# A change to a kernel

A Trainium2 kernel in raw Bass. Each change is traced through the code before it is run; then its result is given, and at the end why.

## The inputs

From the reference program:

~~~python
D_MODEL = 1024
BATCH = 1
SEQ = 512
DEPTH = 1
D_MIX = D_MODEL
HGRN_W = D_MIX // 2
CONV_W = D_MIX - HGRN_W
HGRN_HEADS = 4
HGRN_DV = HGRN_W // HGRN_HEADS
HGRN_DK = 128
HGRN_F = HGRN_HEADS * HGRN_DK
CONV_GROUPS = 8
CONV_K = 3
CHUNK = 64
MEM_LEN = 256
MEM_HEADS = 4
MEM_HD = D_MODEL // MEM_HEADS
D_FF = int(math.ceil(8 * D_MODEL / 3 / 256) * 256)
EPS = 1e-6
IN_COLS = 3 * HGRN_F // HGRN_F * 0 + HGRN_F + HGRN_F + HGRN_W + HGRN_W + 3 * CONV_W
MOBA_HEADS = 8
MOBA_HEAD_DIM = 64
MOBA_BLOCK = 256
MOBA_TOPK = 3
MOBA_Q_CHUNK = 16
MOBA_WIDTH = MOBA_HEADS * MOBA_HEAD_DIM
DIFF_HEADS = 4
DIFF_HEAD_DIM = 64
DIFF_Q_BLOCK = 128
DIFF_WIDTH = DIFF_HEADS * 2 * DIFF_HEAD_DIM
N_BRANCHES = 2
IN_COLS_2 = 3 * MOBA_WIDTH + 3 * DIFF_WIDTH + N_BRANCHES * D_MODEL
D_FF_2 = -(-8 * D_MODEL // (3 * 256)) * 256
NORM_EPS = 1e-6
SUBLN_EPS = 1e-5
ALIBI_MAX_BIAS = 8.0
NEG = -1e30
_drawn_inputs = setup_inputs
def setup_inputs(seed=0):
    out = dict(first_inputs(seed))
    for name, value in second_inputs(seed + 1).items():
        if name != "x":
            out[name + "_2"] = value
    return out
def setup_inputs(seed=0):
    import zlib
    import numpy as np
    out = dict(_drawn_inputs(seed))
    spreads = {}
    factors = {'ffn1_norm': 3.141,
     'lb_param': 8.0,
     'hgrn_out_norm': 5.346,
     'xattn_norm': 8.0,
     'mem_norm': 8.0,
     'ffn2_norm': 5.593,
     'lam_q1_2': 4.186,
     'lam_k1_2': 3.546}
    for name, (base, spread) in spreads.items():
        noise = np.random.default_rng([zlib.crc32(name.encode()), seed]).standard_normal(out[name].shape)
        drawn = base * np.exp(spread * noise) if base else spread * noise
        out[name] = __import__('jax').numpy.asarray(drawn.astype(out[name].dtype))
    for name, factor in factors.items():
        out[name] = (out[name] * factor).astype(out[name].dtype)
    return out
~~~

## The kernel

This version passes the check below. Parts that the changes do not touch are left out, as marked.

~~~python
import math
from contextlib import ExitStack
import concourse.bass as bass
from concourse import mybir
F32 = mybir.dt.float32
F32R = mybir.dt.float32r
I32 = mybir.dt.int32
ACT = mybir.ActivationFunctionType
ALU = mybir.AluOpType
AX_X = mybir.AxisListType.X
P = 128
T = 512
D = 1024
C = D // P
TT = T // P
MEM = 256
FF = 2816
FC = FF // P
HEADS = 4
# ... lines 20 to 27 left out
W = 2048
# ... lines 29 to 35 left out
GATE_UNITS, DOWN_UNITS = FC, FC // 2
FFN_UNITS = GATE_UNITS + DOWN_UNITS
# ... lines 38 to 43 stand in the diff
U_OUT1 = U_K + SQUARE_UNITS
U_ATT = U_OUT1 + SQUARE_UNITS
U_O = U_ATT + ATT_UNITS
U_FFN2 = U_O + SQUARE_UNITS
U_MIX2 = U_FFN2 + FFN_UNITS
U_BRANCH = U_MIX2 + MIX2_UNITS
U_OUT2 = U_BRANCH + BRANCH_UNITS
U_FFN3 = U_OUT2 + SQUARE_UNITS
# ... lines 52 to 58 stand in the diff
STREAMS = [(0 if g == S_FFN1 else 2 if g == S_FINAL else 1) for g in range(7)]
SUMS_BEFORE = [sum(STREAMS[:g]) for g in range(7)]
# ... lines 61 to 71 left out
def two_blocks(nc, a, out):
    with ExitStack() as ctx:
        def sem(name):
            return ctx.enter_context(nc.semaphore(name))
# ... lines 76 to 84 left out
        whi = [sb(f"w_hi{s}", [P, W], F32R) for s in range(2)]
        wlo = [sb(f"w_lo{s}", [P, W], F32R) for s in range(2)]
# ... lines 87 to 89 left out
        nhi = sb("n_hi", [P, C, T], F32R)
        nlo = sb("n_lo", [P, C, T], F32R)
# ... lines 92 to 100 left out
        rstd = sb("rstd", [P, T], F32)
# ... lines 102 to 104 left out
        small = sb("small", [P, 80], F32)
# ... lines 106 to 110 left out
        KB = 1024
# ... lines 112 to 122 left out
        hv = at("hgrn_v", [P, TT, T], F32, arena + 24 * KB)
# ... lines 124 to 126 left out
        mnhi = at("mem_hi", [P, C, MEM], F32R, arena + 57 * KB)
        mnlo = at("mem_lo", [P, C, MEM], F32R, arena + 65 * KB)
# ... lines 129 to 140 left out
        vmh = at("mem_v_hi", [P, 2, D], F32R, arena + 8 * KB)
        vml = at("mem_v_lo", [P, 2, D], F32R, arena)
        qx = at("att_q", [P, C, T], F32, arena + 24 * KB)
# ... lines 144 to 149 left out
        mq = at("moba_q", [P, HEADS, T], F32, arena + 16 * KB)
        dq = at("diff_q", [P, HEADS, T], F32, arena + 24 * KB)
        dk = at("diff_k", [P, HEADS, T], F32, arena + 32 * KB)
        dv = at("diff_v", [P, TT, T], F32, arena + 40 * KB)
        mk = at("moba_k", [P, HEADS, T], F32, arena + 48 * KB)
        kdh = at("map_kk_hi", [P, T], F32R, arena + 92 * KB)
        qst = at("map_q_hi_lo", [P, T], F32R, arena + 94 * KB)
        mv = at("moba_v", [P, TT, T], F32, arena + 56 * KB)
# ... lines 158 to 175 left out
        GG, RTOK, PG, XSQ = 48, 56, 64, 72
        bank = [ctx.enter_context(nc.psum_tensor(f"bank{b}", [P, 512], F32)) for b in range(8)]
        w_loaded = [sem("w_loaded0"), sem("w_loaded1")]
        w_hi_ready, w_lo_ready = sem("w_hi_ready"), sem("w_lo_ready")
        unit_done = sem("unit_done")
# ... lines 181 to 198 left out
        m1_act, m1_dve, m1_fn = sem("m1_act"), sem("m1_dve"), sem("m1_fn")
# ... lines 200 to 210 left out
        tx_done, ptx_ready, ax_done, ax_read, ax_hi, ax_ready = sem("tx_done"), sem("ptx_ready"), sem("ax_done"), sem("ax_read"), sem("ax_hi"), sem("ax_ready")
        qx_scaled, qx_hi, km_hi, km_ready = sem("qx_scaled"), sem("qx_hi"), sem("km_hi"), sem("km_ready")
# ... lines 213 to 218 stand in the diff
        map_inv, map_norm, map_turned, map_pt = sem("map_inv"), sem("map_norm"), sem("map_turned"), sem("map_pt")
# ... lines 220 to 226 left out
        def k_major(w):
            return w.rearrange("(k p) n -> p k n", p=P)
        def pairs(t, L, which):
            return t.rearrange("p (n two l) -> p n two l", two=2, l=L)[:, :, which, :]
        def m1_emptied(v):
# ... lines 232 to 245 stand in the diff
            return [(first + n, c) for n, c in enumerate(order)]
        @block.sync
        def _(sp):
            def slot_free(par, half):
                sp.wait_ge(w_lo_ready, 2 * half + par - 1)
            def load(par, pieces):
                for (lo, hi, form), src in pieces:
                    dst = raw[par][:, lo:hi].rearrange("p (k n) -> p k n", k=form)
                    sp.dma_start(dst, src).then_inc(w_loaded[par], 16)
            def load_square(u, w, k0, c0):
                if u >= 2:
# ... lines 257 to 262 stand in the diff
                if m >= 2:
                    sp.wait_ge(map_scores, 4 * (m - 1))
                for dst, src in ((kdup, mk if m < 8 else dk), (qdup, mq if m < 8 else dq)):
                    for half in range(2):
                        sp.dma_start(dst[m % 2][64 * half:64 * half + 64, :], src[rows, c, :]).then_inc(pair_loaded[m % 2], 16)
            def load_ffn(base, gate, up, down):
                g, p_, d = k_major(gate), k_major(up), k_major(down)
                def gate_up(par, half, n, free):
                    if free:
                        slot_free(par, half)
                    cols = bass.ds(n * P, P)
# ... lines 274 to 295 left out
            for half in range(2):
                cols = slice(D // 2 * half, D // 2 * half + D // 2)
                if half:
                    sp.wait_ge(x_loaded[0][1], 16)
                for i in range(TT):
                    if i == TT - 1 and half == 0:
                        load_first(half, 0)
                    sp.dma_start(x_tok[:, i, cols], xv[:, i, cols]).then_inc(x_loaded[half][i], 16)
                if half:
                    load_first(half, 0)
# ... lines 306 to 312 stand in the diff
            for j in range(SQUARE_UNITS):
                load_square(U_K + j, a["w_kv_mem"][0], 0, 256 * j)
            for j in range(SQUARE_UNITS):
                load_square(U_OUT1 + j, a["w_out"][0], 0, 256 * j)
            for p, (what, h) in enumerate(ATT_ORDER):
# ... lines 318 to 329 stand in the diff
                        sp.dma_start(lamv[:, n, :], a[name].to_broadcast([P, 64])).then_inc(lam_loaded, 16)
# ... lines 331 to 345 left out
            for n in range(2 * TT):
                i, cols = n // 2, slice(T * (n % 2), T * (n % 2) + T)
# ... lines 348 to 416 left out
        def _(pe):
# ... lines 418 to 423 left out
            def dense_released(u, pair, xh, xl):
                unit_split(u)
                s = u % 2
                for m in range(2):
                    for k in range(C):
                        w0 = k * 256 + m * P
# ... lines 430 to 433 left out
            def dense(u, pair, xh, xl, wait_x=None, width=T, hooks=None, order=range(C), released=0):
                unit_split(u)
                s = u % 2
                for n, k in enumerate(order):
                    if wait_x is not None:
                        wait_x(k)
                    for m in range(2):
                        w0 = k * 256 + m * P
                        mm = products(bank[pair + m][:, 0:width], whi[s][:, w0:w0 + P], wlo[s][:, w0:w0 + P],
                                      xh[:, k, :], xl[:, k, :], n == 0, n == C - 1)
                    if n == C - 1:
                        mm.then_inc(unit_done, 1)
                    elif n < released:
# ... lines 447 to 468 stand in the diff
                else:
                    pe.wait_ge(sq_added, add_count(g, C - 1, w))
                pe.matmul(bank[b][:, :], ones[:, :], (sumsq, rstd)[w][:, :], start=True, stop=True).then_inc(sq_summed, 1)
# ... lines 472 to 481 left out
            def after_norm(index):
                return lambda k: pe.wait_ge(n_ready, C * index + k + 1)
            def ffn_products(f, base, index, sums, tokens=False):
                h0 = FC * f
                def gate_up(u, j, par, jj, first, hooks=None):
# ... lines 487 to 489 left out
                    for k in range(C):
                        if first and jj == 0:
                            pe.wait_ge(n_ready, C * index + k + 1)
                        for g in range(2):
                            w0 = (g * C + k) * P
# ... lines 495 to 642 left out
            def hgrn_first(h):
# ... lines 644 to 649 left out
                for j in range(TT):
                    for m in range(4):
                        t0 = slice(P * j + 32 * m, P * j + 32 * m + 32)
                        mm = pe.matmul(bank[4][32 * m:32 * m + 32, 32 * j:32 * j + 32], hk[:, h, t0], hq[:, h, t0],
                                       start=True, stop=True)
                mm.then_inc(diag_done, 1)
                hgrn_level(h, 0)
# ... lines 657 to 663 stand in the diff
                mm.then_inc(o_done, 1)
# ... lines 665 to 667 left out
            def hgrn_hooks(v):
                def then(what, *args):
                    return lambda: what(*args)
                hooks = {}
# ... lines 672 to 684 left out
                for h in range(HEADS):
                    if v == 7 + 2 * h:
                        before = hooks.get(7)
                        hooks[7] = (lambda h, before: lambda: (before() if before else None, hgrn_out(h)))(h, before)
                return hooks
            for v in range(MIX1_UNITS + SQUARE_UNITS):
                u, pair = U_MIX1 + v, 2 * (v % 2)
# ... lines 692 to 699 stand in the diff
                    if v == MIX1_UNITS:
                        pe.wait_ge(mem_ready, 1)
                    dense(u, pair, mnhi, mnlo, width=MEM, hooks=hooks)
# ... lines 703 to 731 left out
            def att_scores(h):
# ... lines 733 to 735 left out
                for i in range(TT):
                    for c in range(2):
                        t0 = slice(i * P, (i + 1) * P)
# ... lines 739 to 743 left out
            def att_turn(h):
# ... lines 745 to 751 left out
                        mm = pe.transpose(bank[6 + m][:, i * P:(i + 1) * P], px[:, i, m * P:(m + 1) * P], ident[:, :])
# ... lines 753 to 759 stand in the diff
                        mm = products(bank[6 + c][:, :], vmh[:, m, w0], vml[:, m, w0], pth[:, m, :], ptl[:, m, :],
                                      m == 0, m == 1)
                    mm.then_inc(ax_done, 1)
            scores, turn, output = att_scores, att_turn, att_out
            att_hooks = [{}, {7: (scores, 0)}, {}, {0: (scores, 1), 3: (turn, 0)}, {2: (output, 0)},
                         {1: (turn, 1), 3: (output, 1), 4: (scores, 2)}, {1: (turn, 2), 3: (scores, 3)},
                         {2: (output, 2)}, {1: (turn, 3), 3: (output, 3)}]
# ... lines 767 to 784 stand in the diff
                    dense(U_O + j, 2 * (j % 2), nhi, nlo, (lambda k: pe.wait_ge(ax_ready, k + 1)) if j == 0 else None,
                          hooks=call(att_hooks[ATT_UNITS]) if j == 0 else None)
                else:
                    dense_released(U_O + j, 2 * (j % 2), nhi, nlo)
            ffn_products(1, U_FFN2, N_FFN2, S_FFN2)
            def map_qk(m, part):
# ... lines 791 to 800 left out
                for i in ((3,), (2, 0), (1,))[part]:
                    b = bank[4 + part]
                    col = 384 if i == 0 else 0
                    out_, t0, s0 = b[:, col:col + P * (i + 1)], slice(i * P, (i + 1) * P), slice(0, P * (i + 1))
# ... lines 805 to 820 left out
            def map_out(m):
# ... lines 822 to 828 stand in the diff
                    else:
                        h = (m - 8) // 2
                        lhs, rows = dv[:, j, P * h:P * h + P], slice(0, P)
# ... lines 832 to 847 left out
            def map_hooks(v):
                if v < 4:
                    return {1: {3: sum_both}, 2: {5: turn_both}}.get(v)
                hooks = {}
                m, o = v - 4, v - 5
                if 0 <= m < MAPS:
                    for part in range(3):
                        hooks[part] = (lambda m, part: lambda: map_qk(m, part))(m, part)
                if has_out(o):
                    for r in range(3):
                        hooks[3 + r] = (lambda o, r: lambda: map_turn(o, r))(o, r)
                    hooks[7] = (lambda o: lambda: map_out(o))(o)
                if has_out(v - 6) and v - 6 >= 8:
                    scores = hooks.get(2)
                    hooks[2] = (lambda scores, h: lambda: (scores() if scores else None, map_sum(h)))(scores, (v - 6 - 9) // 2)
                return hooks
# ... lines 864 to 871 stand in the diff
            for j in range(BRANCH_UNITS):
                u = U_BRANCH + j
                hooks = map_hooks(MIX2_UNITS + j)
# ... lines 875 to 877 left out
                for m in range(4):
# ... lines 879 to 882 left out
                    for k in range(4):
                        if j % 2 == 0 and m == 0:
                            pe.wait_ge(y2_ready, 2 * j + k + 1)
                        w0 = k * 512 + m * P
# ... lines 887 to 890 left out
                        part = (4 * m + k) // 2
# ... lines 892 to 910 left out
        def _(act):
# ... lines 912 to 916 left out
            def split_unit(u):
                if u < UNITS:
                    split(u % 2, u // 2, first=(u < 2))
# ... lines 920 to 1036 left out
            def hgrn_decays(h, levels):
                for l in levels:
                    g, L = LEVELS * h + l, 1 << l
                    if l == 0:
                        act.wait_ge(logf_ready, h + 1)
                    act.wait_ge(sums_ready, 17 * h + 1 + 2 * l)
                    if g >= 2:
                        act.wait_ge(qk_used, g - 1)
                    act.activation(pairs(qk[g % 2][:, :], L, 1), pairs(hf[:, h, :], L, 1), ACT.Exp).then_inc(decay_ready, 1)
                    act.activation(pairs(qk[g % 2][:, :], L, 0), pairs(hsuf[:, :], L, 0), ACT.Exp).then_inc(decay_ready, 1)
            def far_scores(h):
# ... lines 1048 to 1052 left out
                tile = pt[:, :].rearrange("p (j c) -> p j c", c=640)
                act.copy(tile[0:64, :, 64:128], bank[6][0:64, 0:256].rearrange("p (j c) -> p j c", j=TT)).then_inc(scores_act, 1)
# ... lines 1055 to 1062 stand in the diff
                    src = bank[pair + b][:, :]
                    ch = 2 * (v % 2) + b
                    if v < 4 or v in (6, 7):
                        if v < 4:
# ... lines 1067 to 1076 stand in the diff
                        act.copy(kmh[:, 2 * (v - 14) + b, :], bank[pair + b][:, 0:MEM]).then_inc(km_hi, 1)
# ... lines 1078 to 1081 left out
                if v == 2:
                    act.wait_ge(rstd_turned, 1)
                    act.copy(small[:, RTOK:RTOK + TT], bank[7][:, 0:TT]).then_inc(rtok_ready, 1)
# ... lines 1085 to 1101 left out
                for h in range(HEADS):
                    if v == 7 + 2 * h:
# ... lines 1104 to 1106 left out
                        act.copy(osb[:, :], bank[7][:, :]).then_inc(o_copied, 1)
                        act.activation(osq[:, :], bank[7][:, :], ACT.Square).then_inc(o_copied, 1)
                for h in range(HEADS):
# ... lines 1110 to 1116 stand in the diff
                    if v == 7 + 2 * h:
                        act.wait_ge(o_summed, h + 1)
                        act.activation(orstd[:, :], bank[6][:, :], ACT.Ln, scale=1.0 / P, bias=EPS).then_inc(o_rstd, 1)
                        act.wait_ge(o_rstd, 2 * h + 1)
                        act.activation(orstd[:, :], orstd[:, :], ACT.Exp, scale=-0.5).then_inc(o_rstd, 1)
# ... lines 1122 to 1128 left out
                for n, c in y1_order(v):
# ... lines 1130 to 1133 left out
                    src = hq[:, c, :] if c < 4 else cv[:, c - 4, :]
# ... lines 1135 to 1140 left out
            def att_exp(h):
                for i in range(TT):
                    if i % 2 == 0:
                        act.wait_ge(mx_ready, 2 * h + i // 2 + 1)
                    if i == 0 and h:
                        act.wait_ge(tx_done, h)
                    act.activation(px[:, i, :], bank[4 + i // 2][:, (i % 2) * MEM:(i % 2) * MEM + MEM], ACT.Exp,
                                   bias=small[:, 32 + i:33 + i], accum_out=small[:, 36 + i:37 + i]).then_inc(px_ready, 1)
            def att_pt(h):
                act.wait_ge(tx_done, h + 1)
                if h:
                    act.wait_ge(ax_done, 2 * h)
# ... lines 1153 to 1161 stand in the diff
                    act.copy(qxh[:, c, :], qx[:, c, :]).then_inc(qx_hi, 1)
            def att_keep(h):
                for c in range(2):
                    act.wait_ge(ax_done, 2 * h + c + 1)
                    act.copy(qx[:, 2 * h + c, :], bank[6 + c][:, :]).then_inc(ax_read, 1)
            def att_hi(c, source):
                act.copy(nhi[:, c, :], source).then_inc(ax_hi, 1)
            for p, (what, h) in enumerate(ATT_ORDER):
                if what == "v":
                    att_values(h, p)
                elif p not in (1, 5):
                    att_queries(h)
                if p in (3, 4, 7):
                    att_pt({3: 0, 4: 1, 7: 3}[p])
                split_unit(U_ATT + p + 2)
                if p in (1, 5):
                    att_queries(h)
                if p == 1:
                    att_exp(0)
                if p == 3:
                    att_keep(0)
                    att_exp(1)
                elif p == 4:
                    att_keep(1)
                    att_exp(2)
                elif p == 5:
                    att_pt(2)
                    act.wait_ge(unit_done, U_ATT + 6)
                    for c in range(4):
                        att_hi(c, qx[:, c, :])
                elif p == 7:
                    for c in (6, 7):
                        act.wait_ge(ax_done, c + 1)
                        att_hi(c, bank[c][:, :])
                elif p == 6:
                    att_exp(3)
                    for c in (4, 5):
                        act.wait_ge(ax_done, c + 1)
                        att_hi(c, bank[2 + c][:, :])
            for j in range(SQUARE_UNITS):
                if j < 3:
                    split_unit(U_O + j + 2)
            feed(N_FFN2, X_ATT, "ffn2_norm", S_FFN2, U_FFN2 + 1, released=1, last_unit=U_FFN2 - 1)
            split_unit(U_FFN2 + 2)
# ... lines 1206 to 1208 left out
            for c in range(C):
                act.wait_ge(x_ready, C * X_FFN2 + c + 1)
                act.activation(nhi[:, c, :], x[:, c, :], ACT.Copy, scale=small[:, GG + c:GG + c + 1]).then_inc(n_hi_ready, 1)
# ... lines 1212 to 1218 left out
            act.activation(sumsq[:, :], bank[6][:, :], ACT.Ln, scale=1.0 / D, bias=EPS).then_inc(ln_done, 1)
            act.wait_ge(ln_done, R_FINAL + 1)
            act.activation(sumsq[:, :], sumsq[:, :], ACT.Exp, scale=-0.5).then_inc(rstd_ready, 1)
            act.wait_ge(final_steps, 2)
# ... lines 1223 to 1228 stand in the diff
                    w = P * (i + 1)
# ... lines 1230 to 1266 left out
            def y2_hi_part(c):
                act.copy(nhi[:, c, :], (mq[:, c, :] if c < 4 else dq[:, c - 4, :])).then_inc(y2_hi, 1)
            for v in range(MIX2_UNITS + 2):
                if has_out(v - 5):
                    map_y(v - 5)
                if v:
                    split_unit(U_MIX2 + v + 2)
# ... lines 1274 to 1284 stand in the diff
                            act.activation(g_, g_, ACT.Tanh, scale=0.5).then_inc(m2_tanh, 1)
                    if v == 3:
                        act.wait_ge(lam_steps, 2)
                        act.activation(small[:, LEXP:LEXP + 2], small[:, LSUM:LSUM + 2], ACT.Exp).then_inc(lam_exp, 1)
                    if v == 2:
                        act.wait_ge(rstd_turned, 2)
                        act.copy(small[:, RTOK:RTOK + TT], bank[5][:, 0:TT]).then_inc(rtok_ready, 1)
# ... lines 1292 to 1299 stand in the diff
                    act.wait_ge(ya_copied, 8)
# ... lines 1301 to 1354 left out
        def _(dve):
# ... lines 1356 to 1358 left out
            def split_unit(u):
                if u < UNITS:
                    split(u % 2, u // 2)
# ... lines 1362 to 1490 left out
            def near_scores(h):
# ... lines 1492 to 1507 left out
                for m in range(4):
                    r = slice(32 * m, 32 * m + 32)
                    dve.tensor_copy(tile[r, :, 32 * m:32 * m + 32], s32[r, :, :]).then_inc(scores_dve, 1)
                for m in range(2):
                    r = slice(64 * m, 64 * m + 32)
                    dve.tensor_copy(tile[r, :, 64 * m + 32:64 * m + 64],
# ... lines 1514 to 1520 stand in the diff
                        dve.wait_ge(km_hi, c + 1)
                        dve.tensor_tensor(kml[:, c, :], bank[pair + b][:, 0:MEM], kmh[:, c, :].bitcast(F32),
                                          ALU.subtract).then_inc(km_ready, 1)
                if v < 4 or v in (6, 7):
                    dve.wait_ge(rstd_ready, R_MIX1 + 1)
                    dve.wait_ge(unit_done, u + 1)
# ... lines 1527 to 1532 stand in the diff
                    for h in (2 * v, 2 * v + 1):
                        dve.wait_ge(m1_fn, h + 1)
                        dve.tensor_scalar(hq[:, h, :], hq[:, h, :], 128.0 ** -0.5, None, ALU.mult).then_inc(q_scaled, 1)
                if v in (2, 3):
                    for h in (2 * (v - 2), 2 * (v - 2) + 1):
                        dve.wait_ge(m1_fn, 4 + h + 1)
                        dve.tensor_scalar(hf[:, h, :], hf[:, h, :], small[:, OMLB + h:OMLB + h + 1],
                                          small[:, LB + h:LB + h + 1], ALU.mult, ALU.add).then_inc(f_steps, 1)
# ... lines 1541 to 1616 left out
            def att_lo(c, source):
                dve.wait_ge(ax_hi, c + 1)
                return dve.tensor_tensor(nlo[:, c, :], source, nhi[:, c, :].bitcast(F32), ALU.subtract).then_inc(ax_ready, 1)
            def att_pt_lo(h):
                for m in range(2):
                    dve.wait_ge(ptx_hi, 2 * h + m + 1)
                    dve.tensor_tensor(ptl[:, m, :], bank[6 + m][:, :], pth[:, m, :].bitcast(F32), ALU.subtract).then_inc(ptx_ready, 1)
            def att_queries_lo(h):
                for c in (2 * h, 2 * h + 1):
                    dve.wait_ge(qx_hi, c + 1)
                    dve.tensor_tensor(qxl[:, c, :], qx[:, c, :], qxh[:, c, :].bitcast(F32), ALU.subtract).then_inc(qx_ready, 1)
            for p, (what, h) in enumerate(ATT_ORDER):
                if p == 6:
                    att_max(3)
                if what == "q":
                    if p == 0:
# ... lines 1633 to 1647 stand in the diff
                split_unit(U_ATT + p + 2)
                if p == 1:
                    att_max(0)
# ... lines 1651 to 1655 left out
                if head is not None:
                    if p != 6:
                        att_max(head)
                    att_norm(head)
                if p == 5:
                    for c in range(4):
                        att_lo(c, qx[:, c, :])
                if p in (6, 7):
                    for c in range(2 * p - 8, 2 * p - 6):
                        att_lo(c, bank[6 + c % 2][:, :])
            add_square(U_O, 1, N_FFN2, "ffn2_norm")
            split_unit(U_FFN2 + 1)
            ffn_steps(1, U_FFN2, R_FFN2)
            add_down(1, U_FFN2, N_MIX2, lambda c: small[:, GG + c:GG + c + 1])
            split_unit(U_MIX2 + 1)
            for c in range(1, C):
# ... lines 1672 to 1674 left out
                dve.tensor_tensor(rstd[:, :], rstd[:, :], sq[n % 2][:, :], ALU.add).then_inc(sq_added, 1)
# ... lines 1676 to 1758 left out
            def merged_lo(c):
                dve.wait_ge(br_hi, c + 1)
                dve.tensor_tensor(mlo[:, c, :], tmp[c % 2][:, :], mhi[:, c, :].bitcast(F32), ALU.subtract).then_inc(br_ready, 1)
            def y2_lo_part(c):
                dve.wait_ge(y2_hi, c + 1)
# ... lines 1764 to 1785 stand in the diff
                    map_softmax(MAPS - 1)
                    split_unit(U_MIX2 + v + 2)
# ... lines 1788 to 1875 left out
~~~

## The check

Each version is built for the chip and then run in the instruction-level simulator with its race detector on. The run must end, and the outputs must be finite and agree with the reference within bounds. A version can fail by a data race, a semaphore race, a deadlock, NaN or inf, wrong values, a read of memory that it has not written, or a refusal by the build. The simulator fills memory that was never written with NaN and refuses most reads of bytes that still belong to an earlier tile.

## Change 1, to the kernel above

~~~diff
--- before.py
+++ after.py
@@ -38,6 +38,7 @@
 MIX1_UNITS, SQUARE_UNITS, MIX2_UNITS, BRANCH_UNITS = 14, 4, 20, 4
 ATT_ORDER = (("q", 0), ("q", 1), ("v", 0), ("v", 1), ("q", 2), ("q", 3), ("v", 2), ("v", 3))
 ATT_UNITS = len(ATT_ORDER)
+ATT_BANK = (0, 2, 0, 0, 2, 0, 2, 2)
 U_FFN1 = 0
 U_MIX1 = U_FFN1 + FFN_UNITS
 U_K = U_MIX1 + MIX1_UNITS
@@ -52,7 +53,8 @@
 UNITS = U_FFN3 + FFN_UNITS
 ZQ, ZF, ZI, ZG, ZB, ZC, ZU = range(0, 3584, 512)
 MIX1_COLS = [z + 256 * j for z in (ZQ, ZF, ZI, ZG, ZC, ZU, ZB) for j in range(2)]
-MIX2_COLS = [256 * j for j in (0, 2, 1, 3, 4, 5, 6, 8, 7, 9)] + [256 * j for j in range(10, MIX2_UNITS)]
+MIX2_COLS = [256 * j for j in (0, 2, 4, 5, 1, 3, 6, 8, 7, 9)] + [256 * j for j in range(10, MIX2_UNITS)]
+MIX1_VALUES, MIX2_VALUES = (4, 5), (2, 3, 10, 11)
 X_LOAD, X_FFN1, X_MIX1, X_ATT, X_FFN2, X_FINAL, X_MIX2 = range(7)
 N_FFN1, N_MIX1, N_ATT, N_FFN2, N_MIX2, N_FFN3 = range(6)
 S_FFN1, S_MIX1, S_ATT, S_FFN2, S_FINAL, S_POST2, S_FFN3 = range(7)
@@ -213,6 +215,7 @@
         vm_hi, vm_ready, ptx_hi = sem("vm_hi"), sem("vm_ready"), sem("ptx_hi")
         pair_loaded = [sem("pair_loaded0"), sem("pair_loaded1")]
         pair_hi, pair_ready = sem("pair_hi"), sem("pair_ready")
+        v_done = sem("v_done")
         m2_act, m2_dve, m2_tanh = sem("m2_act"), sem("m2_dve"), sem("m2_tanh")
         lam_steps, lam_exp, bias_ready = sem("lam_steps"), sem("lam_exp"), sem("bias_ready")
         map_scores, map_max, map_neg, map_exp = sem("map_scores"), sem("map_max"), sem("map_neg"), sem("map_exp")
@@ -232,14 +235,15 @@
             if v < 4:
                 return m1_dve, 2 * v + 2
             if v < 6:
-                return m1_act, 4 * (v - 3)
+                return m1_act, 2 * (v - 3)
             if v < MIX1_UNITS:
                 return m1_dve, 8 + 2 * (v - 5)
             return km_ready, 2 * (v - MIX1_UNITS + 1)
         def m2_emptied(v):
-            if v in (4, 5, 10, 11):
-                return m2_act, 4 * (v - 3 if v < 6 else v - 7)
-            return m2_dve, 2 * (v + 1 - 2 * (v > 5) - 2 * (v > 11))
+            if v in MIX2_VALUES:
+                return m2_act, 2 * (v - 1 if v < 4 else v - 7)
+            return m2_dve, 2 * (v + 1 - 2 * (v > 3) - 2 * (v > 11))
+        VALUES_BEFORE = {"mix1": 0, "att0": 3, "att1": 4, "moba": 5, "diff": 8}
         def y1_order(v):
             order = {14: (4, 5, 6), 15: (7, 0), 16: (1, 2), 17: (3,)}.get(v, ())
             first = {14: 0, 15: 3, 16: 5, 17: 7}.get(v, 0)
@@ -257,6 +261,10 @@
                     slot_free(u % 2, u // 2)
                 v = k_major(w)[:, k0:k0 + C, c0:c0 + 256]
                 load(u % 2, [((0, W // 2, 4), v[:, 0:4]), ((W // 2, W, 4), v[:, 4:8])])
+            def load_values(u, w, part, c0):
+                slot_free(u % 2, u // 2)
+                v = k_major(w)[:, 4 * part:4 * part + 4, c0:c0 + 512]
+                load(u % 2, [((0, W // 2, 2), v[:, 0:2]), ((W // 2, W, 2), v[:, 2:4])])
             def load_pair(m):
                 c, rows = (m % 8) // 2, slice(64 * (m % 2), 64 * (m % 2) + 64)
                 sp.wait_ge(m2_dve, 4 + 4 * (c // 2) + (8 if m >= 8 else 0))
@@ -306,7 +314,10 @@
                 load_first(half, 1)
             load_ffn(U_FFN1, a["ffn1_gate"][0], a["ffn1_up"][0], a["ffn1_down"][0])
             for j, c0 in enumerate(MIX1_COLS):
-                load_square(U_MIX1 + j, a["w_in"][0], 0, c0)
+                if j in MIX1_VALUES:
+                    load_values(U_MIX1 + j, a["w_in"][0], j - MIX1_VALUES[0], MIX1_COLS[MIX1_VALUES[0]])
+                else:
+                    load_square(U_MIX1 + j, a["w_in"][0], 0, c0)
                 if j == 1:
                     sp.wait_ge(unit_done, U_MIX1)
                     sp.dma_start(mem_tok[:, :, :], a["mem"].rearrange("b (i p) d -> p (b i) d", p=P)).then_inc(mem_loaded, 16)
@@ -318,12 +329,15 @@
                 if what == "q":
                     load_square(U_ATT + p, a["w_q_mem"][0], 0, 256 * h)
                 else:
-                    load_square(U_ATT + p, a["w_kv_mem"][0], 0, D + 256 * h)
+                    load_values(U_ATT + p, a["w_kv_mem"][0], h % 2, D + 512 * (h // 2))
             for j in range(SQUARE_UNITS):
                 load_square(U_O + j, a["w_o_mem"][0], 0, 256 * j)
             load_ffn(U_FFN2, a["ffn2_gate"][0], a["ffn2_up"][0], a["ffn2_down"][0])
             for j, c0 in enumerate(MIX2_COLS):
-                load_square(U_MIX2 + j, a["w_in_2"][0], 0, c0)
+                if j in MIX2_VALUES:
+                    load_values(U_MIX2 + j, a["w_in_2"][0], j % 2, MIX2_COLS[j - j % 2])
+                else:
+                    load_square(U_MIX2 + j, a["w_in_2"][0], 0, c0)
                 if j == 1:
                     sp.wait_ge(unit_done, U_MIX2)
                     for n, name in enumerate(("lam_q1_2", "lam_k1_2", "lam_q2_2", "lam_k2_2")):
@@ -447,22 +461,25 @@
                         mm.then_inc(n_used, 1)
                     if hooks and n in hooks:
                         hooks[n]()
-            def dense_tokens(u, pair, xh, xl, tiles, hooks=None):
+            def dense_values(u, part, first_bank, xh, xl, tiles, hooks=None, free=None):
                 unit_split(u)
                 s = u % 2
-                per = tiles // 2
                 for i in range(tiles):
-                    acc = bank[pair + i // per][:, (i % per) * 256:(i % per) * 256 + 256]
-                    for k in range(C):
-                        t0 = slice(i * P, i * P + P)
-                        w0 = slice(k * 256, k * 256 + 256)
-                        pe.matmul(acc, xh[:, k, t0], whi[s][:, w0], start=(k == 0), stop=False)
+                    if free is not None and i == 2:
+                        pe.wait_ge(*free)
+                    acc, t0 = bank[first_bank + i][:, :], slice(i * P, i * P + P)
+                    for kk in range(4):
+                        k, w0 = 4 * part + kk, slice(kk * 512, kk * 512 + 512)
+                        begin, end = part == 0 and kk == 0, part == 1 and kk == 3
+                        pe.matmul(acc, xh[:, k, t0], whi[s][:, w0], start=begin, stop=False)
                         pe.matmul(acc, xl[:, k, t0], whi[s][:, w0], start=False, stop=False)
-                        mm = pe.matmul(acc, xh[:, k, t0], wlo[s][:, w0], start=False, stop=(k == C - 1))
-                        if i == tiles - 1 and k == C - 1:
+                        mm = pe.matmul(acc, xh[:, k, t0], wlo[s][:, w0], start=False, stop=end)
+                        if kk == 3 and i == tiles - 1:
                             mm.then_inc(unit_done, 1)
-                        if hooks and k % 2 and (2 * i + k // 4) in hooks and k % 4 == 3:
-                            hooks[2 * i + k // 4]()
+                        elif end:
+                            mm.then_inc(v_done, 1)
+                        if hooks and kk % 2 and (2 * i + kk // 2) in hooks:
+                            hooks[2 * i + kk // 2]()
             def sum_over_partitions(g, b=7, w=0):
                 if g == S_FFN1:
                     pe.wait_ge(first_diag, TT)
@@ -657,7 +674,7 @@
             def hgrn_out(h):
                 pe.wait_ge(scores_dve, 6 * h + 6)
                 pe.wait_ge(scores_act, 3 * h + 3)
-                pe.wait_ge(m1_act, 8)
+                pe.wait_ge(m1_act, TT)
                 for j in range(TT):
                     mm = pe.matmul(bank[7][:, P * j:T], hv[:, j, h * P:(h + 1) * P],
                                    pt[:, T * j + P * j:T * j + T], start=(j == 0), stop=(j == TT - 1))
@@ -692,8 +709,8 @@
                 if v >= 2:
                     pe.wait_ge(*m1_emptied(v - 2))
                 hooks = hgrn_hooks(v)
-                if v in (4, 5):
-                    dense_tokens(u, pair, nhi, nlo, TT, hooks)
+                if v in MIX1_VALUES:
+                    dense_values(u, v - MIX1_VALUES[0], 0, nhi, nlo, TT, hooks, m1_emptied(v - 1) if v == 4 else None)
                 elif v < MIX1_UNITS:
                     dense(u, pair, nhi, nlo, after_norm(N_MIX1) if v == 0 else None, hooks=hooks)
                 else:
@@ -753,7 +770,7 @@
                 mm.then_inc(tx_done, 1)
             def att_out(h):
                 pe.wait_ge(ptx_ready, 2 * h + 2)
-                pe.wait_ge(vm_ready, 2 * h + 2)
+                pe.wait_ge(vm_ready, 2 * (h // 2) + 2)
                 for c in range(2):
                     for m in range(2):
                         w0 = slice(h * 256 + c * P, h * 256 + c * P + P)
@@ -767,18 +784,19 @@
             def call(hooks):
                 return {k: (lambda f, h: lambda: f(h))(*what) for k, what in hooks.items()}
             for p, (what, h) in enumerate(ATT_ORDER):
-                if p >= 2:
-                    last, lh = ATT_ORDER[p - 2]
-                    pe.wait_ge(*((qx_scaled, 2 * lh + 2) if last == "q" else (vm_ready, 2 * lh + 2)))
+                if p in (2, 4, 6):
+                    pe.wait_ge(qx_scaled, p)
+                if p == 5:
+                    pe.wait_ge(vm_ready, 2)
                 if what == "q":
-                    dense(U_ATT + p, 2 * (p % 2), nhi, nlo, after_norm(N_ATT) if p == 0 else None, hooks=call(att_hooks[p]))
-                else:
-                    dense_tokens(U_ATT + p, 2 * (p % 2), mnhi, mnlo, 2, call(att_hooks[p]))
+                    dense(U_ATT + p, ATT_BANK[p], nhi, nlo, after_norm(N_ATT) if p == 0 else None, hooks=call(att_hooks[p]))
+                else:
+                    dense_values(U_ATT + p, h % 2, ATT_BANK[p], mnhi, mnlo, 2, call(att_hooks[p]))
                 if p == 0:
                     sum_over_partitions(S_ATT)
             for j in range(SQUARE_UNITS):
                 if j < 2:
-                    pe.wait_ge(vm_ready, 6 + 2 * j)
+                    pe.wait_ge(*((vm_ready, 4) if j else (qx_scaled, 8)))
                 else:
                     pe.wait_ge(x_ready, C * X_ATT + 2 * (j - 1))
                 if j < SQUARE_UNITS - 1:
@@ -822,7 +840,7 @@
                 n = m if m < 8 else 8 + (m - 8) // 2
                 pe.wait_ge(map_pt, 3 * n + 3)
                 pe.wait_ge(map_max, 4 * min(m + 2, MAPS))
-                pe.wait_ge(*m2_emptied((4 if m < 4 else 5) if m < 8 else (10 if m < 12 else 11)))
+                pe.wait_ge(*m2_emptied(3 if m < 8 else 11))
                 for j in range(TT):
                     if m < 8:
                         lhs, rows = mv[:, j, 64 * m:64 * m + 64], slice(64 * (m % 2), 64 * (m % 2) + 64)
@@ -864,8 +882,8 @@
             for v in range(MIX2_UNITS):
                 if v >= 2:
                     pe.wait_ge(*m2_emptied(v - 2))
-                if v in (4, 5, 10, 11):
-                    dense_tokens(U_MIX2 + v, 2 * (v % 2), nhi, nlo, TT, map_hooks(v))
+                if v in MIX2_VALUES:
+                    dense_values(U_MIX2 + v, v % 2, 0, nhi, nlo, TT, map_hooks(v), m2_emptied(v - 1) if v % 2 == 0 else None)
                 else:
                     dense(U_MIX2 + v, 2 * (v % 2), nhi, nlo, after_norm(N_MIX2) if v == 0 else None, hooks=map_hooks(v),
                           released=4 if v == MIX2_UNITS - 1 else 0)
@@ -1055,8 +1073,14 @@
                 act.copy(tile[:, 0:3:2, 128:256], bank[6][:, 256:512].rearrange("p (j c) -> p j c", j=2)).then_inc(scores_act, 1)
                 half = pt[:, 0:1024].rearrange("p (j c) -> p j c", c=512)
                 act.copy(half[:, :, 256:512], bank[7][:, :].rearrange("p (j c) -> p j c", j=2)).then_inc(scores_act, 1)
+            def hgrn_values(i):
+                if i < TT - 1:
+                    act.wait_ge(v_done, VALUES_BEFORE["mix1"] + i + 1)
+                act.activation(hv[:, i, :], bank[i][:, :], ACT.Copy, scale=small[:, RTOK + i:RTOK + i + 1]).then_inc(m1_act, 1)
             for v in range(MIX1_UNITS + SQUARE_UNITS):
                 u, pair = U_MIX1 + v, 2 * (v % 2)
+                if v == 5:
+                    hgrn_values(2)
                 split_unit(u + 2)
                 act.wait_ge(unit_done, u + 1)
                 for b in range(2):
@@ -1067,10 +1091,8 @@
                             buf = (hq, hf)[v // 2][:, ch, :]
                             act.wait_ge(m1_dve, 2 * v + b + 1)
                             act.activation(buf, buf, ACT.Sigmoid if v in (2, 3) else ACT.Silu).then_inc(m1_fn, 1)
-                    elif v < 6:
-                        for i in (2 * b, 2 * b + 1):
-                            act.activation(hv[:, i, 256 * (v % 2):256 * (v % 2) + 256], src[:, 256 * (i % 2):256 * (i % 2) + 256],
-                                           ACT.Copy, scale=small[:, RTOK + i:RTOK + i + 1]).then_inc(m1_act, 1)
+                    elif v == 5 and b:
+                        hgrn_values(3)
                     elif 14 <= v < 18:
                         if v == 14 and b == 0:
                             act.wait_ge(qk_ready, 2 * LEVELS * HEADS)
@@ -1110,7 +1132,11 @@
                     if v == 6 + 2 * h:
                         far_scores(h)
                     if v == 4 + 2 * h:
-                        hgrn_decays(h, range(5))
+                        hgrn_decays(h, range(2))
+                        if v == 4:
+                            hgrn_values(0)
+                            hgrn_values(1)
+                        hgrn_decays(h, range(2, 5))
                     if v == 5 + 2 * h:
                         hgrn_decays(h, range(5, 6))
                 for h in range(HEADS):
@@ -1153,9 +1179,13 @@
                 for m in range(2):
                     act.copy(pth[:, m, :], bank[6 + m][:, :]).then_inc(ptx_hi, 1)
             def att_values(h, p):
-                act.wait_ge(unit_done, U_ATT + p + 1)
-                for m in range(2):
-                    act.copy(vmh[:, m, 256 * h:256 * h + 256], bank[2 * (p % 2) + m][:, 0:256]).then_inc(vm_hi, 1)
+                if h % 2:
+                    for m in range(2):
+                        if m:
+                            act.wait_ge(unit_done, U_ATT + p + 1)
+                        else:
+                            act.wait_ge(v_done, VALUES_BEFORE["att0" if h == 1 else "att1"] + 1)
+                        act.copy(vmh[:, m, 256 * h - 256:256 * h + 256], bank[ATT_BANK[p] + m][:, :]).then_inc(vm_hi, 1)
             def att_queries(h):
                 for c in (2 * h, 2 * h + 1):
                     act.wait_ge(qx_scaled, c + 1)
@@ -1223,6 +1253,11 @@
             act.activation(rstd[:, :], rstd[:, :], ACT.Ln, scale=1.0 / D, bias=EPS).then_inc(ln_done, 1)
             act.wait_ge(ln_done, R_MIX2 + 1)
             act.activation(rstd[:, :], rstd[:, :], ACT.Exp, scale=-0.5).then_inc(rstd_ready, 1)
+            def map_values(v, i):
+                if i < TT - 1:
+                    act.wait_ge(v_done, VALUES_BEFORE["moba" if v < 4 else "diff"] + i + 1)
+                act.activation((mv if v < 4 else dv)[:, i, :], bank[i][:, :], ACT.Copy,
+                               scale=small[:, RTOK + i:RTOK + i + 1]).then_inc(m2_act, 1)
             def map_exps(m):
                 for n, i in enumerate((3, 2, 0, 1)):
                     act.wait_ge(map_neg, m + 1)
@@ -1274,11 +1309,8 @@
                 if v < MIX2_UNITS:
                     act.wait_ge(unit_done, U_MIX2 + v + 1)
                     for b in range(2):
-                        if v in (4, 5, 10, 11):
-                            for i in (2 * b, 2 * b + 1):
-                                act.activation((mv if v < 6 else dv)[:, i, 256 * (v % 2):256 * (v % 2) + 256],
-                                               bank[2 * (v % 2) + b][:, 256 * (i % 2):256 * (i % 2) + 256],
-                                               ACT.Copy, scale=small[:, RTOK + i:RTOK + i + 1]).then_inc(m2_act, 1)
+                        if v in (3, 11):
+                            map_values(v, 2 + b)
                         elif v >= 12:
                             g_ = (ga if v < 16 else gb)[:, 2 * (v % 4) + b, :]
                             act.wait_ge(m2_dve, 16 + 2 * (v - 12) + b + 1)
@@ -1292,8 +1324,14 @@
                         act.wait_ge(rtok_ready, 2)
                 if has_out(v - 5) and v - 5 >= 8:
                     map_root((v - 5 - 9) // 2)
+                if v == 2:
+                    for i in range(2):
+                        map_values(v, i)
                 if 0 <= v - 2 < MAPS:
                     pair_split(v - 2)
+                if v == 10:
+                    for i in range(2):
+                        map_values(v, i)
                 if has_out(v - 4):
                     map_copies(v - 4)
                 if v == MIX2_UNITS - 2:
@@ -1514,7 +1552,8 @@
                                     bank[5][r, 256:384].rearrange("p (j c) -> p j c", j=TT)).then_inc(scores_dve, 1)
             for v in range(MIX1_UNITS + SQUARE_UNITS):
                 u, pair = U_MIX1 + v, 2 * (v % 2)
-                split_unit(u + 2)
+                if v != 3:
+                    split_unit(u + 2)
                 if v >= MIX1_UNITS:
                     for b in range(2):
                         c = 2 * (v - MIX1_UNITS) + b
@@ -1527,6 +1566,8 @@
                     for b in range(2):
                         dve.tensor_tensor((hq, hf, None, hg)[v // 2][:, 2 * (v % 2) + b, :], bank[pair + b][:, :], rstd[:, :],
                                           ALU.mult).then_inc(m1_dve, 1)
+                if v == 3:
+                    split_unit(u + 2)
                 if v == 2:
                     dve.tensor_tensor(tmp[0][:, :], rstd[:, :], rstd[:, :], ALU.mult).then_inc(conv_pad, 1)
                 if v < 2:
@@ -1633,15 +1674,16 @@
                         dve.wait_ge(rstd_ready, R_ATT + 1)
                     dve.wait_ge(unit_done, U_ATT + p + 1)
                     for b in range(2):
-                        dve.scalar_tensor_tensor(qx[:, 2 * h + b, :], bank[2 * (p % 2) + b][:, :], 256.0 ** -0.5, rstd[:, :],
+                        dve.scalar_tensor_tensor(qx[:, 2 * h + b, :], bank[ATT_BANK[p] + b][:, :], 256.0 ** -0.5, rstd[:, :],
                                                  ALU.mult, ALU.mult).then_inc(qx_scaled, 1)
                     if p not in (1, 5):
                         att_queries_lo(h)
-                else:
+                elif h % 2:
                     for m in range(2):
-                        dve.wait_ge(vm_hi, 2 * h + m + 1)
-                        dve.tensor_tensor(vml[:, m, 256 * h:256 * h + 256], bank[2 * (p % 2) + m][:, 0:256],
-                                          vmh[:, m, 256 * h:256 * h + 256].bitcast(F32), ALU.subtract).then_inc(vm_ready, 1)
+                        cols = slice(256 * h - 256, 256 * h + 256)
+                        dve.wait_ge(vm_hi, h - 1 + m + 1)
+                        dve.tensor_tensor(vml[:, m, cols], bank[ATT_BANK[p] + m][:, :],
+                                          vmh[:, m, cols].bitcast(F32), ALU.subtract).then_inc(vm_ready, 1)
                 if p in (3, 4, 7):
                     att_pt_lo({3: 0, 4: 1, 7: 3}[p])
                 head = {3: 1, 4: 2, 6: 3}.get(p)
@@ -1764,22 +1806,24 @@
                 dve.tensor_tensor(nlo[:, c, :], (mq[:, c, :] if c < 4 else dq[:, c - 4, :]), nhi[:, c, :].bitcast(F32),
                                   ALU.subtract).then_inc(y2_ready, 1)
             for v in range(MIX2_UNITS + 2):
-                if v not in (0, MIX2_UNITS - 1):
+                if v not in (0, 1, 9, MIX2_UNITS - 1):
                     split_unit(U_MIX2 + v + 2)
                 if v < MIX2_UNITS:
                     dve.wait_ge(unit_done, U_MIX2 + v + 1)
                     for b in range(2):
-                        src, ch = bank[2 * (v % 2) + b][:, :], 2 * (v % 6 // 2) + b
-                        if v in (0, 2, 6, 8):
-                            dve.scalar_tensor_tensor((mq if v < 4 else dq)[:, ch, :], src, 64.0 ** -0.5, rstd[:, :],
+                        src, ch = bank[2 * (v % 2) + b][:, :], (2 if v in (4, 5, 8, 9) else 0) + b
+                        if v in (0, 4, 6, 8):
+                            dve.scalar_tensor_tensor((mq if v < 6 else dq)[:, ch, :], src, 64.0 ** -0.5, rstd[:, :],
                                                      ALU.mult, ALU.mult).then_inc(m2_dve, 1)
-                        elif v in (1, 3, 7, 9):
-                            dve.tensor_tensor((mk if v < 4 else dk)[:, ch, :], src, rstd[:, :], ALU.mult).then_inc(m2_dve, 1)
+                        elif v in (1, 5, 7, 9):
+                            dve.tensor_tensor((mk if v < 6 else dk)[:, ch, :], src, rstd[:, :], ALU.mult).then_inc(m2_dve, 1)
                         elif v >= 12:
                             if v == 16 and b == 0:
                                 dve.wait_ge(av_done, 8)
                             dve.tensor_tensor((ga if v < 16 else gb)[:, 2 * (v % 4) + b, :], src, rstd[:, :],
                                               ALU.mult).then_inc(m2_dve, 1)
+                if v in (1, 9):
+                    split_unit(U_MIX2 + v + 2)
                 if v == 3:
                     difference_factor()
                 if v == MIX2_UNITS - 1:
~~~

### Trace

1. Hunks in order.
- Constants: ATT_BANK (0,2,0,0,2,0,2,2), reordered MIX2_COLS, MIX1_VALUES (4,5), MIX2_VALUES (2,3,10,11).
- Semaphore `v_done`.
- `m1_emptied`, `m2_emptied`: counts for m1_act and m2_act halved. VALUES_BEFORE is new.
- SP: `load_values` brings 4 k-chunks by 512 columns, used in mix1, attention and mix2.
- PE: `dense_tokens` becomes `dense_values` (two units accumulate into whole banks, tile i in bank first_bank+i).
- PE: `hgrn_out` waits m1_act 4. The mix1 call has `free`. `att_out` waits `vm_ready, 2 * (h // 2) + 2`.
- PE: the attention loop has new bank waits, and `map_out` and the mix2 call change.
- ACT: `hgrn_values`, a split `hgrn_decays`, `att_values` only for odd h, and `map_values`.
- DVE: split order at v=3 (mix1) and v=1, 9 (mix2). Attention values only for odd h. Mix2 channel map.

2. Is a values unit loaded in the layout that PE reads? `load_values` puts 2 chunks of 512 in each 1024-column half, so chunk kk lies at kk*512. PE reads `slice(kk * 512, kk * 512 + 512)` with k = 4*part + kk. At mix1 v=4, part is 0 with k 0..3; at v=5, part is 1 with k 4..7. A 512-column fp32 output fills exactly one bank. `begin` falls only at part 0, kk 0 of each tile, so each bank gets one start and no second group shares it. The layouts agree.

3. Counts of `v_done`. It rises when `end` holds and i is not the last tile, so 3 times in mix1, 1 in each attention pair, 3 in moba and 3 in diff. The running bases are 0, 3, 4, 5, 8, exactly VALUES_BEFORE. The last tile is signalled by `unit_done`, and readers of the last tile wait for that.

4. Mix2 map. v=0 takes column 0 (mq 0,1), v=1 column 512 (mk 0,1), v=2,3 both start at column 1024 (parts 0,1), v=4 column 256 (mq 2,3), v=5 column 768 (mk 2,3). DVE has ch base 2 for v in (4,5,8,9). m2_dve reads 4 after v=1, 8 after v=5, 12 after v=7 and 16 after v=9. `load_pair(4)` waits for 8, which v=5 supplies. `m2_emptied(4)` = 2*(5-2) = 6, and `m2_emptied(12)` = 2*(13-4) = 18. m2_act: v=2 gives 2, v=3 gives 4, v=10 gives 6, v=11 gives 8. `map_values(2, 0)` comes after the wait on rtok_ready 2 in the v==2 block. These hold.

5. Bank reuse in mix2. Unit v=2 writes banks 0,1 after m2_dve 2 and reaches bank 2 only after `free` = m2_dve 4. Unit v=4 writes banks 0,1 after m2_act 2, and v=5 writes banks 2,3 after m2_act 4. The DVE order at v=1, drain and then split of unit 3, does not stop PE, since unit 2 is already split. This is ordered.

6. Mix1: could `hgrn_values(1)` block ACT while PE's hook in v=5 needs a later decay level? ACT does levels 0 and 1, then waits v_done 2, set after tile 1 of v=5. PE passes hook keys 0, 1 and 2 before that. The keys of the levels are in omitted lines, so this place stays undecided.

7. Attention banks. p=0 uses banks 0,1 (q0); p=1 uses 2,3 (q1); p=2,3 use 0,1 (values of heads 0 and 1). p=4 uses 2,3; p=5 uses 0,1; p=6,7 use 2,3. p=2 waits qx_scaled 2, p=4 waits 4, p=5 waits vm_ready 2, p=6 waits qx_scaled 6. For U_O, j=0 waits qx_scaled 8 and j=1 waits vm_ready 4. Each bank is drained before its rewrite.

8. Counts of `vm_ready`. DVE increments only under `elif h % 2`: two at p=3 (h=1) and two at p=7 (h=3). So value 4 needs the DVE body of p=7, which waits vm_hi 3 and 4. `vm_hi` 4 comes from ACT `att_values(3, 7)`, m=1, after `act.wait_ge(unit_done, U_ATT + p + 1)`, that is, all of unit p=7.

9. When does PE ask for those values? `att_hooks` is unchanged.
- p=4 has {2: output 0}: att_out(0) waits vm_ready 2, supplied after p=3. This is satisfied.
- p=5 has output 1, also vm_ready 2. Satisfied.
- p=7 has {2: (output, 2)}: att_out(2) waits 2*(2//2)+2 = 4.

10. Does that hook fire inside unit p=7? `dense_values` with tiles=2 calls key 2*i + kk//2 for odd kk; key 2 is i=1, kk=1. The unit's `unit_done` increment is at i=1, kk=3, later in PE's program. PE therefore stands at vm_ready >= 4 with unit p=7 unfinished. At that point vm_ready is 2, and even the m=0 half can bring it only to 3. The old code waited 2*2+2 = 6, met by v2 at p=6; now head 2's values also need part 1, computed in p=7 itself.

11. A second edge closes the same ring. In ACT's p=6 body, `for c in (4, 5): act.wait_ge(ax_done, c + 1)` waits for 5 and 6. These come from att_out(2). ACT thus never reaches `att_values(3, 7)` even for m=0, so vm_hi stays 2. PE waits on DVE, DVE waits on ACT's vm_hi 3 (or on earlier lo parts), and ACT waits on PE's ax_done 5. No schedule frees it, because each queue is in program order.

12. Could an omitted line raise vm_ready? The former waits 2h+2 matched just the printed DVE increments, two per head, so there is no sign of another source.

13. Remaining places, in brief. The `att_values` column range 256h-256..256h+256 matches `att_out`'s h*256. The moved `mv` writes lie at arena+56..64 KB; other tenants there are partly omitted. Both come after, or matter less than, the ring.

14. Weighing: the cycle at attention unit p=7 is certain on every schedule. The undecided mix1 place would be the same class if it fails. Values and bank ordering up to there appear sound, so the forecast is that the run stops with PE waiting for vm_ready 4, ACT for ax_done 5, and DVE behind them.

Verdict before the run: it deadlocks (chance of passing: 3 in 100).

### Result

The version deadlocked.

~~~text
DeadlockException: Deadlock detected!
simulate(): machine quiescent with 56 timeline(s) still parked — deadlock:
  core 0 I-337: parked on SemWait { wait: SyncWait { sync_type: semaphore, id: 103, ant_name: Some("w_lo_ready"), wait_mode: sem_ge_imm, wait_value: Some(65), wait_reg: None }, receive_overhead_ns: 0 }
  core 0 I-3835: parked on SemWait { wait: SyncWait { sync_type: semaphore, id: 207, ant_name: Some("vm_ready"), wait_mode: sem_ge_imm, wait_value: Some(4), wait_reg: None }, receive_overhead_ns: 29 }
~~~

## Trying a fix

Steps 8 to 11 found it. I-3835's `vm_ready` wait for 4 is `att_out(2)`; I-337's `w_lo_ready` wait for 65 fits SP loading `U_O + 3`. Two of 56 waits are printed. Output 2 must follow unit p=7, and its ACT and DVE readers must follow the value copies.

~~~diff
--- before.py
+++ after.py
@@ -781,5 +781,5 @@
             att_hooks = [{}, {7: (scores, 0)}, {}, {0: (scores, 1), 3: (turn, 0)}, {2: (output, 0)},
                          {1: (turn, 1), 3: (output, 1), 4: (scores, 2)}, {1: (turn, 2), 3: (scores, 3)},
-                         {2: (output, 2)}, {1: (turn, 3), 3: (output, 3)}]
+                         {3: (output, 2)}, {1: (turn, 3), 3: (output, 3)}]
             def call(hooks):
                 return {k: (lambda f, h: lambda: f(h))(*what) for k, what in hooks.items()}
@@ -1202,4 +1202,8 @@
                 elif p not in (1, 5):
                     att_queries(h)
+                if p == 7:
+                    for c in (4, 5):
+                        act.wait_ge(ax_done, c + 1)
+                        att_hi(c, bank[2 + c][:, :])
                 if p in (3, 4, 7):
                     att_pt({3: 0, 4: 1, 7: 3}[p])
@@ -1226,7 +1230,4 @@
                 elif p == 6:
                     att_exp(3)
-                    for c in (4, 5):
-                        act.wait_ge(ax_done, c + 1)
-                        att_hi(c, bank[2 + c][:, :])
             for j in range(SQUARE_UNITS):
                 if j < 3:
@@ -1685,4 +1686,7 @@
                         dve.tensor_tensor(vml[:, m, cols], bank[ATT_BANK[p] + m][:, :],
                                           vmh[:, m, cols].bitcast(F32), ALU.subtract).then_inc(vm_ready, 1)
+                if p == 7:
+                    for c in (4, 5):
+                        att_lo(c, bank[2 + c][:, :])
                 if p in (3, 4, 7):
                     att_pt_lo({3: 0, 4: 1, 7: 3}[p])
@@ -1703,6 +1707,6 @@
                     for c in range(4):
                         att_lo(c, qx[:, c, :])
-                if p in (6, 7):
-                    for c in range(2 * p - 8, 2 * p - 6):
+                if p == 7:
+                    for c in (6, 7):
                         att_lo(c, bank[6 + c % 2][:, :])
             add_square(U_O, 1, N_FFN2, "ffn2_norm")
~~~

Key 3 fires after unit p=7 signals `unit_done`, so ACT and DVE can raise `vm_ready` to 4. Chunks 4 and 5 are then split before `att_pt(3)`, which needs turn 3, so banks 6 and 7 are likely free for it. Counts and order of `ax_hi` and `ax_ready` stay. The remaining risk is mix2, which the deadlock hid: left-out lines hold arena tenants around `mv` and the place of `map_exps`. Its printed counts agree, so a pass is likely. Chance of passing: 80 in 100.

The patched version passed the check.

The run confirms that the cycle is gone and that no second fault stops the check; the patched version was not run on a chip. The patch cures the fault: `att_out(2)` now follows its producer's signal. It gives up issuing output 2 amid unit p=7's matmuls. Key 0 of the first `U_O` unit, before turn 3, may be another place; it was not tried. That banks 6 and 7 are free for turn 3 was a guess at left-out lines of `att_turn`. No run tested a hunk alone.

## Why change 1 failed

The deciding rule comes from the code: each queue in the ring stands at a wait that only an instruction behind one of the ring's own waits can satisfy. Before the change, head 2's values came whole from unit p=6, ahead of the hook that used them. A chip would hang too; the Trainium skill's "Debugging Trainium Hangs" lists unsatisfiable semaphore waits as a cause.

The trace in hindsight. The forecast was right, and step 10 decided it: the hook stands before the unit's own `unit_done`.

Step 11 offers two places for DVE, and the first, "DVE waits on ACT's vm_hi 3", is false. By program order DVE stops earlier, in p=6, where `att_lo(4, ...)` waits `ax_hi` 5; the bracketed "or on earlier lo parts" is the one that holds. The message does not choose between the two, since DVE splits `U_O + 1` at p=7 after both waits. The step's ACT part holds by the code.

The result settles step 12's doubt: no left-out line raised `vm_ready` to 4 in time. Step 6, left open on omitted hook keys, is settled as well: the run went past mix1 and reached attention. Step 13's aliasing of `mv` rested on left-out lines and was not reached by the failing run; the patched version passed with those writes in place, so the check found no fault there.

To carry over. When a result that one unit produced is spread over two accumulating units, recompute for each consumer hook whether its wait can be met without any instruction that stands behind the hook in its own queue, and check the other engines' waits on that consumer's output.
